# A change to a kernel

A Trainium2 kernel in Tile. Each change is traced through the code before it is run; then its result is given, and at the end why.

## The inputs

From the reference program:

~~~python
D_MODEL = 1024
BATCH = 1
SEQ = 512
DEPTH = 2
N_MIXERS = 2
D_PLE = 256
D_FF = 2816
RMS_EPS = 1e-6
SSD_EXPAND = 2
SSD_D_INNER = SSD_EXPAND * D_MODEL
SSD_HEAD_DIM = 64
SSD_HEADS = SSD_D_INNER // SSD_HEAD_DIM
SSD_GROUPS = 8
SSD_D_STATE = 128
SSD_CONV = 5
SSD_CHUNK = 128
SSD_BC = SSD_GROUPS * SSD_D_STATE
SSD_CONV_DIM = SSD_D_INNER + 4 * SSD_BC
SSD_IN_DIM = SSD_D_INNER + SSD_CONV_DIM + 2 * SSD_HEADS
GRID_W = 64
NA_HEAD_DIM = 64
NA_HEADS = D_MODEL // NA_HEAD_DIM
NA_WIN_ROWS = 8
NA_WIN_COLS = 16
NA_QBLOCK_COLS = 16
NA_KBLOCK_COLS = NA_QBLOCK_COLS + NA_WIN_COLS
NA_RPB_ROWS = 2 * NA_WIN_ROWS - 1
NA_RPB_COLS = 2 * NA_WIN_COLS - 1
N_SSD_LAYERS = (DEPTH + 1) // 2
N_NA_LAYERS = DEPTH // 2
kernel_name = "bidir_hybrid_ssd_natten_macaron"
~~~

The reference program's inputs, by name, type and shape:

~~~text
x: float32 [1, 512, 1024]
p: float32 [2, 1, 512, 256]
ffn1_norm: float32 [2, 1024]
ffn1_w_gu: float32 [2, 1024, 5632]
ffn1_w_down: float32 [2, 2816, 1024]
mix_norm: float32 [2, 1024]
ffn2_norm: float32 [2, 1024]
ffn2_w_gu: float32 [2, 1024, 5632]
ffn2_w_down: float32 [2, 2816, 1024]
ple_norm: float32 [2, 1024]
ple_w_gate: float32 [2, 1024, 1024]
ple_w_proj: float32 [2, 256, 1024]
ple_post_norm: float32 [2, 1024]
ssd_w_in: float32 [1, 1024, 8256]
ssd_conv_w: float32 [1, 5, 6144]
ssd_conv_b: float32 [1, 6144]
ssd_dt_bias: float32 [1, 2, 32]
ssd_a_log: float32 [1, 2, 32]
ssd_d: float32 [1, 32]
ssd_norm: float32 [1, 2048]
ssd_w_out: float32 [1, 2048, 1024]
na_w_qkv: float32 [1, 1024, 3072]
na_q_norm: float32 [1, 64]
na_k_norm: float32 [1, 64]
na_rpb: float32 [1, 16, 15, 31]
na_w_out: float32 [1, 1024, 1024]
~~~

## The kernel

This version passes the check below. Parts that the changes do not touch are left out, as marked.

~~~python
from contextlib import ExitStack
import concourse.bass as bass
import concourse.tile as tile
from concourse import mybir
from concourse._compat import with_exitstack
F32 = mybir.dt.float32
F32R = mybir.dt.float32r
I32 = mybir.dt.int32
AF = mybir.ActivationFunctionType
ALU = mybir.AluOpType
AX = mybir.AxisListType
P = 128
T = 512
D = 1024
KD = D // P
DEPTH = 2
FF = 2816
NF = FF // P
FIRST = ((0, 6), (6, 10), (10, 14), (14, 18), (18, 22))
OTHERS = ((0, 4), (4, 8), (8, 12), (12, 16), (16, 22))
HT = T // 2
EPS = 1e-6
NH = 32
NG = 8
NC = T // P
NEG = -1.0e30
SCRATCH = 1024
FILL = 12288 - 10016
C_G1, C_GM, C_G2, C_GP, C_GQ = 0, 16, 32, 48, 64
C_SN = 80
C_D = 96
C_CW = 112
C_CB = 352
C_DTB, C_NQ, C_NK = 400, 401, 402
C_N = 403
M_LE, M_GE, M_GT, M_LT, M_ID, M_BLK, M_SEL = 0, 128, 256, 384, 512, 640, 768
M_N = 896
KC0 = (0, 8, 24, 32)
VAR = (0, 1, 1, 2)
TURN = (0, 3, 1, 4, 5, 2, 6)
def ffn_order(chunks):
# ... lines 42 to 45 left out
    for c in range(1, len(chunks)):
        a, b = chunks[c]
        blocks = [(p, i) for p in range(a // 2, b // 2) for i in TURN]
        begun = d = 4 if c == 1 else 0
        for n, (p, i) in enumerate(blocks):
            yield "block", p, i
            while d < KD and (d - begun + 1) * len(blocks) <= (KD - begun) * (n + 1):
# ... lines 53 to 58 left out
def trunk(ctx, tc, A, out):
    nc = tc.nc
    v, s, g, te, sy = nc.vector, nc.scalar, nc.gpsimd, nc.tensor, nc.sync
    cp = ctx.enter_context(tc.tile_pool(name="cp", bufs=1))
    sp = ctx.enter_context(tc.tile_pool(name="sp", bufs=12))
    fp = ctx.enter_context(tc.tile_pool(name="fp", bufs=1))
    v.memset(fp.tile([P, FILL // 4], F32, name="fill")[:, :1], 0.0)
    wp = ctx.enter_context(tc.tile_pool(name="wp", bufs=4))
    bp = ctx.enter_context(tc.tile_pool(name="bp", bufs=1))
    ps = ctx.enter_context(tc.tile_pool(name="ps", bufs=2, space=bass.MemoryType.PSUM))
    dp = ctx.enter_context(tc.tile_pool(name="dp", bufs=1, space=bass.MemoryType.DRAM))
    uid = [0]
    def nm(t):
        uid[0] += 1
        return f"{t}{uid[0]}"
    def sm(shape, dt=F32):
        return sp.tile([P] + list(shape), dt, name=nm("sm"), tag="sm", bufs=12)
    def slot(tag, bufs):
        return lambda dt=F32: bp.tile([P, T], dt, name=nm(tag), tag=tag, bufs=bufs)
    hs, t2, sc, sq = slot("hs", 8), slot("t2", 7), slot("sc", 15), slot("sq", 4)
    def md(dt=F32):
        return bp.tile([P, 2, T], dt, name=nm("md"), tag="md", bufs=24)
    def xa(dt=F32R):
        return md(dt)
    def rt(dt=F32):
        return bp.tile([P, T], dt, name=nm("rt"), tag="rt", bufs=3)
    def bank(tag, bufs):
        return ps.tile([P, T], F32, name=nm("ps"), tag=tag, bufs=bufs)
    mm_bank = lambda: bank("mm", 5)
    px_bank = lambda: bank("px", 3)
    cst = cp.tile([P, C_N], F32, name="cst")
    h = [hs() for _ in range(KD)]
    msk = cp.tile([P, M_N], F32, name="msk")
    ones_d = cp.tile([P, P], F32, name="ones_d")
    v.memset(ones_d, 1.0 / D)
    mean = {}
    for scale in (1.0, 4.0, 0.5):
        mean[scale] = cp.tile([P, P], F32R, name=f"mean{len(mean)}")
        s.mul(out=mean[scale], in_=ones_d, mul=scale)
    idle = ps.tile([P, T], F32, name="idle", tag="px", bufs=3)
    for _ in range(14):
        te.matmul(out=idle[:, :P], lhsT=ones_d, rhs=ones_d, start=True, stop=True)
    warm = cp.tile([P, 1], F32, name="warm")
    ident = msk[:, M_ID:M_ID + P]
    def col(i):
        return cst[:, i:i + 1]
    def park(k):
        hd = dp.tile([P, T], F32, name=nm("hd"))
        sy.dma_start(out=hd, in_=h[k])
        h[k] = None
        return hd
    def fetch(k, hd):
        h[k] = hs()
        sy.dma_start(out=h[k], in_=hd)
    stop = A.get("stage", 4 * DEPTH)
    def plan():
        for i in range(stop):
            l, w = divmod(i, 4)
            if w in (0, 2):
                gu, gw, dn = [A[f"w_{x}{2 * l + w // 2}"] for x in ("gu", "gw", "dn")]
                chunks = FIRST if i == 0 else OTHERS
                plain = chunks[0][1]
                def ahead(p, i_):
                    if i_ == 0:
                        yield "g", [gw[p - plain // 2, x, y] for x, y in ((1, 0), (0, 0), (1, 1), (0, 1))]
                    yield "s", (p, i_)
                for what, *a in ffn_order(chunks):
                    if what == "plain":
                        for x in range(2):
                            yield "u", gu[a[0], x]
                            if 2 * a[0] + x == (6 if i == 0 else 3):
                                for n in range(3):
                                    yield from ahead(plain // 2, n)
                    elif what == "block":
                        yield "o", a
                        if a[1] in TURN[4:] and a[0] < NF // 2 - 1:
                            yield from ahead(a[0] + 1, TURN.index(a[1]) - 4)
                    elif what in ("down", "pair"):
                        b = chunks[a[0]]
                        for d in range(a[1], a[1] + 1 + (what == "pair")):
                            yield "u", dn[d, :, b[0] * P:b[1] * P]
                    elif w == 2:
                        for n in range(2):
                            yield "u", A["w_proj"][l, n]
            elif w == 3:
                for n in range(KD):
                    yield "u", A["w_gate"][l, n]
            elif l % 2 == 0:
                for n in range(65):
                    yield "u", A["w_in"][n]
                for x in range(2):
                    for d in range(KD):
                        yield "u", A["w_out"][d, :, x * 1024:(x + 1) * 1024]
            else:
                for n in range(24):
                    yield "u", A["w_qkv"][n]
                for d in range(KD):
                    yield "u", A["w_ao"][d]
    todo = list(plan())
    loads = [x for what, a in todo if what in "gu"
             for x in (zip(a, ("wr", "wr", "md", "md")) if what == "g" else [(a, "wr")])]
    todo = iter(todo)
    raws, ready, splits, group, blocks = [], [], [], [], {}
    waiting = {"wr": 0, "md": 0}
    def load_unit():
        src, tag = loads.pop(0)
        raw = wp.tile([P, 1024], F32, name=nm("wr"), tag="wr", bufs=4) if tag == "wr" else wide()
        n = src.shape[-1]
        sy.dma_start(out=raw[:, :n], in_=src)
        raws.append((raw, n, tag))
        waiting[tag] += 1
    def take():
        if not raws:
            load_unit()
        raw, n, tag = raws.pop(0)
        waiting[tag] -= 1
        return raw, n
    def top_up():
        while loads and waiting[loads[0][1]] < {"wr": 3, "md": 2}[loads[0][1]]:
            load_unit()
    def split_raw(raw, n):
        hi = wp.tile([P, 1024], F32R, name=nm("wh"), tag="wh", bufs=3)
        splits.append(s.copy(out=hi[:, :n], in_=raw[:, :n]))
        lo = wp.tile([P, 1024], F32R, name=nm("wl"), tag="wl", bufs=3)
        split_raw.low = v.tensor_sub(out=lo[:, :n], in0=raw[:, :n], in1=hi[:, :n])
        ready.append((hi, lo))
    def wide():
        return md().rearrange("p a b -> p (a b)")
    def prep_next():
        item = next(todo, None)
        if item is None:
            return False
        what, a = item
        if what == "u":
            split_raw(*take())
        elif what == "g":
            group[:] = [take()[0] for _ in range(4)]
        elif what == "s":
            p, i = a
            a21, a11, a22, a12 = group
            with tc.issue_after(split_raw.low.ins):
                if i == 0:
                    blocks[p] = {0: a11, 2: a21, 3: wide(), 4: a12, 6: a22}
                    v.tensor_add(out=blocks[p][3], in0=a21, in1=a22)
                elif i == 1:
                    blocks[p][1] = blocks[p][5] = wide()
                    v.tensor_sub(out=blocks[p][1], in0=blocks[p][3], in1=a11)
                else:
                    v.tensor_sub(out=a21, in0=a11, in1=a21)
        else:
            p, i = a
            if i == 5:
                form_fifth(p)
            split_raw(blocks[p][i], 1024)
            if i == 1:
                unformed.add(p)
        top_up()
        return True
    unformed = set()
    def form_fifth(p):
        if p in unformed:
            unformed.discard(p)
            b = blocks[p]
            v.tensor_sub(out=b[5], in0=b[4], in1=b[5])
    def unit(last=False):
        while (not last or not ready) and len(ready) < 3 and prep_next():
            pass
        return ready.pop(0)
    def ahead(norm):
        with tc.issue_after(norm.ss.last.ins):
            for _ in range(4):
                prep_next()
    def part(xp, x, cols):
        return xp[x][:, cols] if isinstance(xp, tuple) else xp[:, x, cols]
    def gemm(pt, w, pairs, first=True, last=True, off=0, cols=slice(0, T), behind=False):
        hi, lo = w
        n = len(pairs)
        for k, xp in enumerate(pairs):
            sl = slice((off + k) * P, (off + k + 1) * P)
            m = te.matmul(out=pt, lhsT=hi[:, sl], rhs=part(xp, 0, cols), start=first and k == 0, stop=False)
            if behind and k == 0:
                tc.keep_in_program_order(m)
            te.matmul(out=pt, lhsT=hi[:, sl], rhs=part(xp, 1, cols), start=False, stop=False)
            gemm.last = te.matmul(out=pt, lhsT=lo[:, sl], rhs=part(xp, 0, cols), start=False,
                                  stop=last and k == n - 1)
    def side_by_side(pts, pairs, mid=None, at=4, then=None):
        ws = [unit() for _ in pts]
        k = len(pairs) - 1
        for pt, w in zip(pts, ws):
            c = min(at, k) if mid and pt is pts[-1] else k
            gemm(pt, w, pairs[:c], last=False)
            if mid and pt is pts[-1] and at <= k:
                mid()
            if then and c < k:
                gemm(pt, w, pairs[c:c + 1], first=False, last=False, off=c)
                then()
                c += 1
            if c < k:
                gemm(pt, w, pairs[c:k], first=False, last=False, off=c)
        for pt, w in zip(pts, ws):
            gemm(pt, w, pairs[k:], first=False, off=k)
        if mid and at > k:
            mid()
    def split(dst, src, gain):
        if gain is None:
            cast = s.copy(out=dst[:, 0, :], in_=src)
            split.low = v.tensor_sub(out=dst[:, 1, :], in0=src, in1=dst[:, 0, :])
        else:
            cast = s.activation(out=dst[:, 0, :], in_=src, func=AF.Copy, scale=gain)
            split.low = v.scalar_tensor_tensor(out=dst[:, 1, :], in0=src, scalar=gain, in1=dst[:, 0, :],
                                               op0=ALU.mult, op1=ALU.subtract)
        return cast
    def newton_rsqrt(m, y, a):
        v.tensor_scalar(out=y.bitcast(I32), in0=m.bitcast(I32), scalar1=1, scalar2=None, op0=ALU.arith_shift_right)
        v.tensor_scalar(out=y.bitcast(I32), in0=y.bitcast(I32), scalar1=-1, scalar2=0x5F3759DF,
                        op0=ALU.mult, op1=ALU.add)
        for _ in range(3):
            v.tensor_mul(out=a, in0=y, in1=y)
            v.scalar_tensor_tensor(out=a, in0=a, scalar=-0.5, in1=m, op0=ALU.mult, op1=ALU.mult)
            last = v.scalar_tensor_tensor(out=y, in0=a, scalar=1.5, in1=y, op0=ALU.add, op1=ALU.mult)
        return last
    def seeded_rsqrt(m, y, a):
        s.activation(out=y, in_=m, func=AF.Ln)
        s.activation(out=y, in_=y, func=AF.Exp, scale=-0.5)
        s.activation(out=a, in_=y, func=AF.Square)
        v.scalar_tensor_tensor(out=a, in0=a, scalar=-0.5, in1=m, op0=ALU.mult, op1=ALU.mult)
        v.scalar_tensor_tensor(out=y, in0=a, scalar=1.5, in1=y, op0=ALU.add, op1=ALU.mult)
    class SumSq:
        def __init__(self):
            self.acc = None
        def add(self, src, fast=False):
            q = sq()
            s.activation(out=q, in_=src, func=AF.Square)
            if self.acc is None:
                self.acc = q
            else:
                (v if fast else g).tensor_add(out=self.acc, in0=self.acc, in1=q)
        def begin(self, scale=1.0, eps=EPS, behind=None):
            self.scale, self.hi, self.lo = scale, sq(F32R), rt(F32R)
            cast = s.copy(out=self.hi, in_=self.acc)
            with tc.issue_after((behind or cast).ins):
                s.preload_act_table_set("natural_log_exp_and_others")
            self.last = v.scalar_tensor_tensor(out=self.lo, in0=self.acc, scalar=eps * D / (scale * P), in1=self.hi,
                                               op0=ALU.add, op1=ALU.subtract)
        def spread(self, follows=None):
            pt = px_bank()
            for k, x in enumerate((self.hi, self.lo)):
                te.matmul(out=pt, lhsT=mean[self.scale], rhs=x, start=k == 0, stop=k == 1)
            y, a = rt(), self.acc
            s.activation(out=y, in_=pt, func=AF.Ln)
            s.activation(out=y, in_=y, func=AF.Exp, scale=-0.5)
            square = s.activation(out=a, in_=y, func=AF.Square)
            if follows is not None:
                with tc.issue_after(square.ins):
                    s.preload_act_table(follows)
            v.scalar_tensor_tensor(out=a, in0=a, scalar=-0.5, in1=pt, op0=ALU.mult, op1=ALU.mult)
            v.scalar_tensor_tensor(out=y, in0=a, scalar=1.5, in1=y, op0=ALU.add, op1=ALU.mult)
            self.y = y
        def end(self):
            return self.y
    class Norm:
        def __init__(self, gain, alloc=xa):
            self.gain = gain
            self.alloc = alloc
            self.ss = SumSq()
            self.pairs = []
        def prep(self, k, count=True):
            pr = self.alloc()
            self.last_cast = split(pr, h[k], col(self.gain + k))
            self.pairs.append(pr)
            if count:
                self.count(k)
        def count(self, k, fast=False):
            self.ss.add(h[k], fast=fast or k == KD - 1)
        def begin(self, half=False):
            if half:
                self.ss.begin(4.0, 4.0 * EPS)
            else:
                self.ss.begin()
        def spread(self, follows):
            self.ss.spread(follows)
        def end(self):
            return self.ss.end()
    def ffn(norm, nxt, between=None, first=None, at=4):
        R = [None]
        mids = {}
        held = []
        def mid():
            norm.begin()
            ahead(norm)
# ... lines 349 to 382 left out
        def activate(f, pg, pu):
            gm = t2()
            v.tensor_mul(out=gm, in0=pg, in1=R[0])
            s.activation(out=gm, in_=gm, func=AF.Silu)
            um = t2()
            v.tensor_mul(out=um, in0=pu, in1=R[0])
            v.tensor_mul(out=um, in0=um, in1=gm)
            m = md(F32R)
            split(m, um, None)
            mids[f] = m
        xs = [[None] * 4 for _ in range(7)]
        spare = []
        def sc_r():
            return bp.tile([P, T], F32R, name=nm("sc"), tag="sc", bufs=15)
# ... lines 397 to 419 left out
            def room():
                if kk < 3:
                    return sc_r(), sc_r()
                m = md(F32R)
                return m[:, 0, :], m[:, 1, :]
# ... lines 425 to 432 left out
        def block(p, i):
# ... lines 434 to 458 left out
            def whole(to, more=False):
                half = [to[:, j * HT:(j + 1) * HT] for j in range(2)]
                for j, o in enumerate(half):
                    if more:
                        first = v.tensor_add(out=o, in0=pt[j][:, HT:], in1=o)
                    else:
                        first = s.copy(out=o, in_=pt[j][:, HT:])
                for j, o in enumerate(half):
                    with tc.issue_after(first.ins):
                        whole.last = v.tensor_add(out=o, in0=pt[j][:, :HT], in1=o)
            if i in (0, 1):
# ... lines 470 to 473 left out
                if i == 0:
                    with tc.issue_after(whole.last.ins):
                        form_fifth(p)
            elif i == 3:
                k["q"] = t2()
                s.copy(out=k["q"], in_=pt[0])
            elif i in (5, 4):
                to = "u" if i == 5 else "s"
                v.tensor_add(out=k[to], in0=pt[0], in1=k[to])
                s.activation(out=k[to], in_=k[to], func=AF.Silu)
            elif i == 2:
                whole(k["q"], True)
                v.tensor_mul(out=k["q"], in0=k["q"], in1=k["u"])
                k["hl"] = md(F32R), md(F32R)
                for j in range(2):
                    mids[2 * p + j] = tuple(y[:, j, :] for y in k["hl"])
                halve(k["hl"], k["q"], slice(HT, T))
            else:
                w = t2()
                whole(w)
                v.tensor_mul(out=k["s"], in0=w, in1=k["s"])
                halve(k["hl"], k["s"], slice(0, HT))
        def halve(hl, x, c):
            x = x.rearrange("p (j t) -> p j t", j=2)
            s.copy(out=hl[0][:, :, c], in_=x)
            v.tensor_sub(out=hl[1][:, :, c], in0=x, in1=hl[0][:, :, c])
        made, left, owed = None, [0, 1, 2, 3], []
        chunks = FIRST if first else OTHERS
        for what, *a in ffn_order(chunks):
            if what == "plain":
                if left and R[0] is not None:
                    sums(left.pop(0))
                gate_up(a[0])
            elif what == "block":
                if between and a in ([chunks[-1][0] // 2, 0], [NF // 2 - 1, 4]):
                    next(between)
# ... lines 510 to 513 left out
                owed = []
            elif what == "between":
                made = between and next(between)
            else:
                c, d = a
                last = c == len(chunks) - 1
                mine = [mids[f] for f in range(*chunks[c])]
                if what == "pair":
                    pts = [(mm_bank if d else px_bank)() for _ in range(2)]
                    side_by_side(pts, mine)
                    owed += [(d, pts[0]), (d + 1, pts[1])]
                    continue
                pt = mm_bank() if last else px_bank()
                gemm(pt, unit(last and d == KD - 1), mine)
                v.scalar_tensor_tensor(out=h[d], in0=pt, scalar=0.5, in1=h[d], op0=ALU.mult, op1=ALU.add)
                if last:
# ... lines 530 to 533 left out
    def ple_proj(l):
# ... lines 535 to 547 left out
        for n in range(KD):
            if n % 4 == 0:
                w = unit()
            pt = mm_bank()
            gemm(pt, w, prs, off=2 * (n % 4))
            if n % 2 == 0:
                cur = xa(F32)
            dst = cur[:, n % 2, :]
            s.copy(out=dst, in_=pt)
            ss.add(dst)
            pp.append(dst)
        def finish():
            r3 = ss.end()
            for n in range(KD):
                pp[n] = (pp[n], r3)
        yield pp, (lambda: ss.begin(4.0, 4.0 * EPS)), ss.spread, finish
    def ple(l, norm, pp, nxt):
        halves = (slice(0, T // 2), slice(T // 2, T))
        def gate(n, pt, R, cs):
            if isinstance(pp[n], tuple):
                p_, r3 = pp[n]
                tc.keep_in_program_order(
                    v.scalar_tensor_tensor(out=p_, in0=p_, scalar=col(C_GQ + 8 * l + n), in1=r3, op0=ALU.mult,
                                           op1=ALU.mult))
                pp[n] = p_
            u = t2()[:, cs]
            v.tensor_mul(out=u, in0=pt, in1=R[:, cs])
            s.activation(out=u, in_=u, func=AF.Tanh)
            v.scalar_tensor_tensor(out=u, in0=u, scalar=1.0, in1=pp[n][:, cs], op0=ALU.add, op1=ALU.mult)
            v.tensor_add(out=h[n][:, cs], in0=h[n][:, cs], in1=u)
        R = None
        for n in range(KD):
            if n == KD - 1 and nxt is done:
                w = unit()
                for x, cs in enumerate(halves):
                    pt = mm_bank()
                    gemm(pt[:, cs], w, norm.pairs, cols=cs)
                    gate(n, pt[:, cs], R, cs)
                    (sy, s)[x].dma_start(out=out[:, n, cs], in_=h[n][:, cs])
                continue
            pt = mm_bank()
            w = unit(n == KD - 1)
            c = 1 if n == 1 else KD
            gemm(pt, w, norm.pairs[:c], last=c == KD, behind=n == 0)
            if n == 1:
                norm.spread(AF.Tanh)
                gemm(pt, w, norm.pairs[c:], first=False, off=c)
            if n == 0:
                norm.begin(half=True)
                held = pt
                continue
            if n == 1:
                R = norm.end()
                gate(0, held, R, slice(0, T))
                nxt(0)
            for cs in ((slice(0, T),) if n < KD - 1 else halves):
                gate(n, pt[:, cs], R, cs)
            nxt(n)
    def ssd(norm, nxt):
        ccw = cp.tile([P, 288], F32, name="ccw")
        v.tensor_scalar(out=ccw, in0=cst[:, C_CW:C_CW + 288], scalar1=0.5, scalar2=None, op0=ALU.mult)
        ea = cp.tile([P, 64], F32, name="ea")
        sy.dma_start(out=ea, in_=A["alog"].to_broadcast([P, 64]))
        ones_t = cp.tile([P, P], F32, name="ones_t")
        v.memset(ones_t, 1.0)
        hk = list(h)
        hd = [park(k) for k in range(KD)]
        ptd = mm_bank()
        gemm(ptd, unit(), norm.pairs)
        norm.begin()
        pt0, w0 = mm_bank(), unit()
        gemm(pt0, w0, norm.pairs[:1], last=False)
        norm.spread(None)
        tc.keep_in_program_order(s.activation(out=ea, in_=ea, func=AF.Exp))
        R = norm.end()
        gemm(pt0, w0, norm.pairs[1:], first=False, off=1)
        keep = md()
        dtk = keep[:, 0, :].rearrange("p (c k) -> p c k", c=NC)
        cum = keep[:, 1, :256].rearrange("p (d c h) -> p d c h", d=2, c=NC)
        dte = keep[:, 1, 256:].rearrange("p (d c h) -> p d c h", d=2, c=NC)
        cdec = cp.tile([P, 3, 2, 32], F32, name="cdec")
        crow = dp.tile([2, NH, T], F32, name="crow")
        vrow = dp.tile([2, NH, T], F32, name="vrow")
        zf = t2()
        v.tensor_mul(out=zf[:64], in0=ptd[:64], in1=R[:64])
        s.activation(out=zf[:64], in_=zf[:64], func=AF.Identity, bias=cst[:64, C_DTB:C_DTB + 1])
        xn = []
        for k in range(KD):
            t = t2()
            v.scalar_tensor_tensor(out=t, in0=hk[k], scalar=col(norm.gain + k), in1=R, op0=ALU.mult, op1=ALU.mult)
            xn.append(md(F32R))
            split(xn[k], t, None)
            if k == 5:
                prep_next()
        def steps():
            c4 = lambda ap: ap.rearrange("p (c k) -> p c k", c=NC)
            pt = px_bank()
            for c in range(NC):
                te.transpose(out=pt[:, c * 64:(c + 1) * 64], in_=zf[:64, c * P:(c + 1) * P], identity=ident[:64, :64])
            z, e, q, acc = [sc()[:, :256] for _ in range(4)]
            s.copy(out=z, in_=pt[:, :256])
            v.scalar_tensor_tensor(out=e, in0=z, scalar=-1.0, in1=z, op0=ALU.mult, op1=ALU.max)
            s.activation(out=e, in_=e, func=AF.Exp, scale=-1.0)
            v.tensor_scalar(out=q, in0=e, scalar1=2.0, scalar2=None, op0=ALU.add)
            v.reciprocal(out=q, in_=q)
            g.tensor_mul(out=e, in0=e, in1=q)
            g.tensor_mul(out=q, in0=e, in1=e)
            v.tensor_scalar(out=acc, in0=q, scalar1=1.0 / 15, scalar2=None, op0=ALU.mult)
            for i in (13, 11, 9, 7, 5, 3):
                v.scalar_tensor_tensor(out=acc, in0=acc, scalar=1.0 / i, in1=q, op0=ALU.add, op1=ALU.mult)
            v.scalar_tensor_tensor(out=acc, in0=acc, scalar=1.0, in1=e, op0=ALU.add, op1=ALU.mult)
            v.tensor_scalar(out=z, in0=z, scalar1=0.0, scalar2=None, op0=ALU.max)
            v.scalar_tensor_tensor(out=dtk[:, :, :64], in0=c4(acc), scalar=2.0, in1=c4(z), op0=ALU.mult, op1=ALU.add)
            v.tensor_scalar(out=dtk[:, :, 64:], in0=dtk[:, :, :64], scalar1=1.0e-37, scalar2=None, op0=ALU.max)
            steps.log = s.activation(out=dtk[:, :, 64:], in_=dtk[:, :, 64:], func=AF.Ln)
            da = c4(q)
            v.scalar_tensor_tensor(out=da, in0=dtk[:, :, :64], scalar=-1.0,
                                   in1=ea.unsqueeze(1).to_broadcast([P, NC, 64]), op0=ALU.mult, op1=ALU.mult)
            yield
            pc = px_bank()
            for i, (mk, o) in enumerate(((M_LE, 0), (M_GE, 32), (M_GT, 0), (M_LT, 32))):
                te.matmul(out=pc[:, i * P:(i + 1) * P], lhsT=msk[:, mk:mk + P], rhs=da[:, :, o:o + 32],
                          start=True, stop=True)
            s.copy(out=keep[:, 1, :256], in_=pc[:, :256])
            s.activation(out=keep[:, 1, 256:], in_=pc[:, 256:], func=AF.Exp)
            pz = px_bank()
            te.matmul(out=pz[:, :256], lhsT=ones_t, rhs=da, start=True, stop=True)
            for st in range(3):
                for dr in range(2):
                    c = st if dr == 0 else 3 - st
                    s.activation(out=cdec[:, st, dr, :], in_=pz[:, c * 64 + dr * 32:c * 64 + dr * 32 + 32], func=AF.Exp)
            v.tensor_mul(out=dte, in0=dte, in1=dtk[:, :, :64].rearrange("p c (d h) -> p d c h", d=2))
            pr = px_bank()
            rowt = sc()
            for dr in range(2):
                te.transpose(out=pr[:, dr * P:(dr + 1) * P], in_=keep[:, 1, dr * P:(dr + 1) * P], identity=ident)
            s.copy(out=rowt[:, :256], in_=pr[:, :256])
            s.activation(out=rowt[:, 256:], in_=pr[:, :256], func=AF.Exp)
            def lines(to, x):
                for c in range(NC):
                    sy.dma_start(out=to[:, :, cs(c)].rearrange("d h t -> h d t"),
                                 in_=rowt[c * 32:(c + 1) * 32, x:x + 256].rearrange("h (d t) -> h d t", d=2))
            lines(crow, 0)
            yield
            lines(vrow, 256)
            yield
        ydram = dp.tile([16, P, T], F32, name="ydram")
        ss = SumSq()
        def conv(src, ct, dst, after=None):
            a = t2()
            w = lambda j: ccw[:, j * 48 + ct:j * 48 + ct + 1]
            conv.tap = s.activation(out=a, in_=src, func=AF.Identity, scale=w(2), bias=ccw[:, 240 + ct:241 + ct])
            if after:
                with tc.issue_after(conv.tap.ins):
# ... lines 702 to 707 left out
            def close():
                th = t2()
                with tc.issue_after(steps.log.ins):
                    tanhs.append(s.activation(out=th, in_=a, func=AF.Tanh))
                v.scalar_tensor_tensor(out=dst, in0=th, scalar=1.0, in1=a, op0=ALU.add, op1=ALU.mult)
            return close
        tanhs = []
        def project(gi):
# ... lines 716 to 719 left out
            for i in range(8):
                raw = gi == 0 and i < 3
                if gi == 0 and i == 0:
                    pt = pt0
                else:
                    pt, w = mm_bank(), unit()
                    c = 6 if gi == 0 and i == 6 else KD
                    gemm(pt, w, (norm.pairs if raw else xn)[:c], last=c == KD)
                    if c < KD:
                        with tc.issue_after(gemm.last.ins):
                            next(sizes)
                        gemm(pt, w, xn[c:], first=False, off=c)
                if gi > 1 and i == 0:
                    yield
                if i < 6:
                    if raw:
                        xb = t2()
                        v.tensor_mul(out=xb, in0=pt, in1=R)
# ... lines 738 to 745 left out
                if i > 5:
                    th = t2()
                    s.activation(out=th, in_=pt, func=AF.Tanh, scale=0.5)
                    v.scalar_tensor_tensor(out=zt[:, i - 6, :], in0=th, scalar=1.0, in1=pt, op0=ALU.add, op1=ALU.mult)
                yield bt, ct_, xt, zt
        def bc4(ap):
            return ap.unsqueeze(2).to_broadcast([P, 4, 64])
        def f4(ap):
            return ap.rearrange("p (a b) -> p a b", a=4)
        cs = lambda c: slice(c * P, (c + 1) * P)
        def expo(gi, j):
            hd, dr = 4 * gi + j // 2, j % 2
            cb = hs()
            sy.dma_start(out=cb, in_=crow[dr, hd:hd + 1, :].to_broadcast([P, T]))
            e = sc()
            for c in range(NC):
                s.activation(out=e[:, cs(c)], in_=cb[:, cs(c)], func=AF.Relu, scale=-1.0,
                             bias=cum[:, dr, c, hd:hd + 1])
            for c in range(NC):
                s.activation(out=e[:, cs(c)], in_=e[:, cs(c)], func=AF.Exp, scale=-1.0,
                             bias=dtk[:, c, 64 + dr * 32 + hd:65 + dr * 32 + hd])
            return e
        def spaced(j):
            with tc.issue_after(conv.tap.ins):
                return expo(0, j)
        def scan(gi, bt, ct_, xt, zt, e0):
            h0 = 4 * gi
            es = list(e0)
            def need(n):
                while len(es) <= min(7, n + (gi == 0)):
                    es.append(spaced(len(es)) if gi == 0 else expo(gi, len(es)))
            def masked(j):
                g.tensor_mul(out=es[j], in0=es[j], in1=cbm[j % 2])
                if j % 2:
                    g.tensor_add(out=es[j - 1], in0=es[j - 1], in1=es[j])
            tok = []
            for c in range(NC):
                pt = px_bank() if c % 2 == 0 else mm_bank()
                srcs = [xt[:, 0], xt[:, 1]] + [bt[:, dr] for dr in range(2) if c != 3 - 3 * dr]
                w_ = P * len(srcs)
                for i, src in enumerate(srcs):
                    te.transpose(out=pt[:, cs(i)], in_=src[:, cs(c)], identity=ident)
                if c % 2 == 0:
                    tk = md()
                copied[:] = [s.copy(out=tk[:, c % 2, :w_], in_=pt[:, :w_])]
                tok.append(tk[:, c % 2, :])
            if gi == NG - 1:
# ... lines 793 to 849 left out
            def within(j):
                pd = px_bank()
                for c in range(NC):
                    for hh in range(2):
                        o = (2 * j + hh) * 64
                        te.matmul(out=pd[hh * 64:(hh + 1) * 64, cs(c)], lhsT=tok[c][:, o:o + 64],
                                  rhs=es[4 * j + 2 * hh][:, cs(c)], start=c == 0, stop=c == NC - 1)
                y = sc()
                v.scalar_tensor_tensor(out=y, in0=xt[:, j, :], scalar=col(C_D + 2 * gi + j), in1=pd,
                                       op0=ALU.mult, op1=ALU.add)
                return y
# ... lines 861 to 882 left out
                def finish():
                    v.tensor_mul(out=y, in0=y, in1=zt[:, j, :])
                    ss.add(y)
                    if gi == NG - 1:
                        late.append(y)
                    else:
                        sy.dma_start(out=ydram[2 * gi + j], in_=y)
# ... lines 890 to 920 left out
        def row(k, pr):
            if k in rows:
                return rows.pop(k)
            yt = pr[:, 1, :].bitcast(F32)
            sy.dma_start(out=yt, in_=ydram[k])
            return yt
        def early_rows():
            for k in range(6):
                rows[k] = t2()
                sy.dma_start(out=rows[k], in_=ydram[k])
            for k in (6, 7):
                held_[k] = md(F32R)
                rows[k] = row(k, held_[k])
        def later_rows():
            for k in range(8, 14):
                rows[k] = t2()
                sy.dma_start(out=rows[k], in_=ydram[k])
        held_, row_cast, casts = {}, [], {}
        copied = []
        def pairs_of(ks):
            res = []
            for k in ks:
                pr = held_.pop(k) if k in held_ else md(F32R)
                yt = row(k, pr) if k < 14 else late[k - 14]
                cast = casts[k] = split(pr, yt, col(C_SN + k))
                if k < 6:
                    row_cast[:] = [cast, split.low]
                res.append(pr)
            return res
# ... lines 950 to 974 left out
        def count(gi, i):
            if gi == NG - 1:
                return 1
            if gi:
                return int(0 < i < 7)
            return (0, 0, 1, 1, 1, 1, 2, 1)[i]
        before = None
# ... lines 982 to 1041 left out
    def attention(norm, nxt):
        hd = [park(k) for k in range(KD)]
        gqk = cp.tile([P, 1], F32, name="gqk")
        v.scalar_tensor_tensor(out=gqk, in0=col(C_NQ), scalar=0.125, in1=col(C_NK), op0=ALU.mult, op1=ALU.mult)
        kz, stacked = [], {}
        R = None
        sel_ = sc(F32R)
        sel = sel_[:, :P]
        s.copy(out=sel, in_=msk[:, M_SEL:M_SEL + P])
        def stack(src, a):
            kt = md(F32R)
            for x in range(2):
                sy.dma_start(out=kt[x * 64:(x + 1) * 64].bitcast(F32), in_=src[a * 64:(a + 1) * 64])
            return kt
        unlaid = []
        def lay(j, kn):
            if j < 2:
                stacked[j] = [stack(kn.bitcast(F32), a) for a in range(2)]
            else:
                kz[j] = dp.tile([P, 2, T], F32, name=nm("kd"))
                sy.dma_start(out=kz[j], in_=kn.bitcast(F32))
        def keys(js):
            nonlocal R
            raw, sq_, wait = [], [], []
            for j in js:
                if j == 7:
                    yield
                if j == 0:
                    pts = [mm_bank(), mm_bank()]
                    side_by_side(pts, norm.pairs, norm.begin, 7)
                    wait += enumerate(pts)
                if j < 2:
                    continue
                pt = mm_bank()
                if j == 2:
                    w = unit()
                    norm.spread(None)
                    R = norm.end()
# ... lines 1080 to 1107 left out
            rkd = dp.tile([8, T], F32, name=nm("rkd"))
# ... lines 1109 to 1130 left out
        row_factor = cp.tile([P, NC], F32, name="row_factor")
        def turn_factor():
            pr = px_bank()
            for c in range(NC):
                te.transpose(out=pr[:, c * 64:(c + 1) * 64], in_=R[:64, c * P:(c + 1) * P], identity=ident[:64, :64])
            s.copy(out=row_factor, in_=pr[:, :256].rearrange("p (c k) -> p c k", c=NC)[:, :, 0])
# ... lines 1137 to 1150 left out
        def half_gemm(pt, w, half):
            gemm(pt, w, norm.pairs[4 * half:4 * half + 4], first=half == 0, last=half == 1, off=4 * half,
                 behind=True)
        def project(j):
# ... lines 1155 to 1168 left out
            qs = [bp.tile([P, T], F32R, name=nm("hs"), tag="hs", bufs=8) for _ in range(2)]
# ... lines 1170 to 1172 left out
            for a in range(2):
                r_ = slice(a * 64, (a + 1) * 64)
                qt = bp.tile([P, T], F32R, name=nm("hs"), tag="hs", bufs=8)
# ... lines 1176 to 1207 left out
        def attend(j):
            bias, qk, rq = made.pop(j)
            st, pT = {}, {}
            def scores(bs):
                pscore = [px_bank() for _ in range(2)]
                for n, b in enumerate(bs):
                    for (qt, kt), p in zip(qk, pscore):
                        for y in range(2):
                            te.matmul(out=p[:, n * 256:(n + 1) * 256], lhsT=qt[:, b * P:(b + 1) * P],
                                      rhs=kt[:, y, KC0[b] * 8:KC0[b] * 8 + 256], start=y == 0 and n == 0,
                                      stop=y == 1 and n == 1)
                for n, b in enumerate(bs):
                    soften(b, [p[:, n * 256:(n + 1) * 256] for p in pscore])
# ... lines 1221 to 1240 left out
            def turn(b):
                pp = (px_bank, mm_bank)[b % 2]()
                x = st.pop(b)
                for i in range(4):
                    te.transpose(out=pp[:, i * P:(i + 1) * P], in_=x[:, i * P:(i + 1) * P], identity=ident)
                y = pT[b] = sc()
                s.copy(out=y, in_=pp)
            def weigh(po):
                vk = by_token[j // 2]
                for b in (3, 0, 2, 1):
                    y = pT.pop(b)
                    for u in range(2):
                        for a in range(2):
                            i = 2 * a + u
                            te.matmul(out=po[a * 64:(a + 1) * 64, b * P:(b + 1) * P],
                                      lhsT=vk[b][u][:, (j % 2) * P + a * 64:(j % 2) * P + (a + 1) * 64],
                                      rhs=y[:, i * P:(i + 1) * P], start=b == 3 and u == 0, stop=b == 1 and u == 1)
# ... lines 1258 to 1265 left out
            if j % 2 == 0:
                yield
            po = mm_bank()
            weigh(po)
            op = opr[j] = md(F32R)
# ... lines 1271 to 1273 left out
        def out_start():
            for d in range(4):
                pt, w = mm_bank(), unit()
                gemm(pt, w, opr[:3], last=False, behind=True)
                yield
                gemm(pt, w, opr[3:6], first=False, last=False, off=3, behind=True)
                outs.append((pt, w))
                yield
# ... lines 1282 to 1290 left out
        for j in range(9):
            beside = project(j) if j < 8 else out_start()
            for n, _ in enumerate(beside):
                due = (j, n) == (0, 1) or n in (1, 3) and 0 < j < 6 and (j, n) != (5, 3)
                if due and (j, n) != (1, 1):
# ... lines 1296 to 1305 left out
        for d in range(KD):
            if d < 4:
                pt, w = outs[d]
                gemm(pt, w, opr[6:], first=False, off=6)
            else:
                pt = mm_bank()
                gemm(pt, unit(d == KD - 1), opr)
            fetch(d, hd[d])
            v.tensor_add(out=h[d], in0=pt, in1=h[d])
            nxt(d)
    done = lambda d: sy.dma_start(out=out[:, d, :], in_=h[d])
    gains = [c + 8 * l for l in range(DEPTH) for c in (C_G1, C_GM, C_G2, C_GP)]
    n = Norm(C_G1)
    begun = [(loads.pop(0)[0], wp.tile([P, 1024], F32, name=nm("wr"), tag="wr", bufs=4)) +
             tuple(md(F32R).rearrange("p a b -> p (a b)") for _ in range(2)) for _ in range(4)]
    s.dma_start(out=cst[:, :C_GM], in_=A["cst"][:, :C_GM])
    s.activation(out=warm, in_=ones_d[:, 0:1], func=AF.Silu)
    for _ in begun:
        next(todo)
    def half(x):
        return slice(512 * x, 512 * x + 512)
    def bring(u, x):
        sy.dma_start(out=begun[u][1][:, half(x)], in_=begun[u][0][:, half(x)])
    def cut(u, x):
        src, raw, hi, lo = begun[u]
        cast = s.copy(out=hi[:, half(x)], in_=raw[:, half(x)])
        v.tensor_sub(out=lo[:, half(x)], in0=raw[:, half(x)], in1=hi[:, half(x)])
        return cast
    order = (0, (0, 0), (1, 0), 1, (2, 0), (3, 0), 2, 3, (0, 1), (1, 1), 4, 5, (2, 1), (3, 1), 6, 7)
    for o in order:
        if isinstance(o, int):
            sy.dma_start(out=h[o], in_=A["x"][:, o, :])
        else:
            bring(*o)
    top_up()
    sy.dma_start(out=cst[:, C_GM:], in_=A["cst"][:, C_GM:])
    sy.dma_start(out=msk, in_=A["msk"])
    for o in order:
        if isinstance(o, int):
            n.prep(o, False)
        else:
            last_cut = cut(*o)
    def first(pts, pairs):
        done_ = [0] * 4
        here, cut_ = 0, [0] * 4
        for o in order:
            if isinstance(o, int):
                here = o + 1
            else:
                cut_[o[0]] += 1
            for u in range(4):
                while done_[u] < min(here, 4 * cut_[u]):
                    k = done_[u]
                    gemm(pts[u], begun[u][2:], pairs[k:k + 1], first=k == 0, last=k == KD - 1, off=k)
                    done_[u] += 1
        prep_next()
        with tc.issue_after(splits[-1].ins):
            for k in range(KD):
                n.count(k, True)
        while len(ready) < 3:
            prep_next()
    for i in range(stop):
        l, w = divmod(i, 4)
        last = i == stop - 1
        m = None if last else Norm(gains[i + 1], (lambda: md(F32R)) if w == 2 else xa)
        nxt = done if last else m.prep
        if w == 0:
            ffn(n, nxt, first=first if i == 0 else None, at=8)
        elif w == 1:
            (ssd if l % 2 == 0 else attention)(n, nxt)
        elif w == 2:
            pp = ffn(n, nxt, ple_proj(l))
        else:
            ple(l, n, pp, nxt)
        n = m
def prepare(inp):
    import numpy as np
    def units(w):
        k, n = w.shape[0] // P, w.shape[1] // P
        return w.reshape(k, P, n, P).transpose(2, 1, 0, 3).reshape(n, P, k * P)
    f = {k: np.asarray(a) for k, a in inp.items()}
    o = {}
    o["x"] = f["x"][0].T.reshape(KD, P, T).transpose(1, 0, 2)
    p = f["p"][:, 0].reshape(DEPTH, 8, 64, 2, P)
    o["p"] = p.transpose(0, 4, 3, 2, 1).reshape(DEPTH, P, 2, T)
    for i in (1, 2):
        gu = f[f"ffn{i}_w_gu"]
        for l in range(DEPTH):
            k = 2 * l + i - 1
            plain = (OTHERS if k else FIRST)[0][1]
            g_ = units(gu[l]).reshape(2, NF, P, 1024).transpose(1, 0, 2, 3)
            o[f"w_gu{k}"] = g_[:plain]
            gw = g_[plain:].reshape((NF - plain) // 2, 2, 2, P, 2, 512).transpose(0, 2, 4, 3, 1, 5)
            o[f"w_gw{k}"] = gw.reshape((NF - plain) // 2, 2, 2, P, 1024)
            o[f"w_dn{k}"] = units(f[f"ffn{i}_w_down"][l])
    o["w_gate"] = np.stack([units(f["ple_w_gate"][l]) for l in range(DEPTH)])
    o["w_proj"] = np.stack([units(f["ple_w_proj"][l]).reshape(2, 4, P, 256).transpose(0, 2, 1, 3).reshape(2, P, 1024)
                            for l in range(DEPTH)])
    wi = f["ssd_w_in"][0]
    wi = units(np.concatenate([wi, np.zeros((D, 64), wi.dtype)], 1))
    order = [64]
    for gi in range(NG):
        order += [32 + gi, 48 + gi, 40 + gi, 56 + gi, 16 + 2 * gi, 17 + 2 * gi, 2 * gi, 2 * gi + 1]
    o["w_in"] = wi[order]
    o["w_out"] = units(f["ssd_w_out"][0])
    wq = units(f["na_w_qkv"][0])
    order = list(range(8, 16))
    wv = f["na_w_qkv"][0][:, 2 * D:].reshape(2, 4, P, 4, 256).transpose(3, 0, 2, 1, 4).reshape(8, P, 4 * 256)
    wq = np.concatenate([wq[:16], wv])
    for j in range(8):
        order += [j, 16 + j]
    o["w_qkv"] = wq[order]
    o["w_ao"] = units(f["na_w_out"][0])
    cst = np.zeros((P, C_N), np.float32)
    cols = lambda a: a.reshape(-1, P).T
    for l in range(DEPTH):
        for c, nme in ((C_G1, "ffn1_norm"), (C_GM, "mix_norm"), (C_G2, "ffn2_norm"), (C_GP, "ple_norm"),
                       (C_GQ, "ple_post_norm")):
            cst[:, c + 8 * l:c + 8 * l + 8] = cols(f[nme][l])
    cst[:, C_SN:C_SN + 16] = cols(f["ssd_norm"][0])
    cst[:, C_D:C_D + 16] = cols(np.repeat(f["ssd_d"][0], 64))
    for j in range(5):
        cst[:, C_CW + 48 * j:C_CW + 48 * (j + 1)] = cols(f["ssd_conv_w"][0, j])
    cst[:, C_CB:C_CB + 48] = cols(f["ssd_conv_b"][0])
    cst[:64, C_DTB] = f["ssd_dt_bias"][0].reshape(-1)
    cst[:, C_NQ] = np.concatenate([f["na_q_norm"][0]] * 2)
    cst[:, C_NK] = np.concatenate([f["na_k_norm"][0]] * 2)
    o["cst"] = cst
    o["alog"] = f["ssd_a_log"][0].reshape(1, 64)
    i = np.arange(P)
    msk = np.zeros((P, M_N), np.float32)
    msk[:, M_LE:M_LE + P] = i[:, None] <= i
    msk[:, M_GE:M_GE + P] = i[:, None] >= i
    msk[:, M_GT:M_GT + P] = i[:, None] > i
    msk[:, M_LT:M_LT + P] = i[:, None] < i
    msk[:, M_ID:M_ID + P] = i[:, None] == i
    msk[:, M_BLK:M_BLK + P] = (i[:, None] // 64 == i // 64) / 64.0
    for j in range(8):
        for a in range(2):
            msk[a * 64:(a + 1) * 64, M_SEL + 16 * j + 2 * j + a] = 1.0 / 64
    o["msk"] = msk
    rpb = f["na_rpb"][0]
    qi, r, kj, kr = np.ix_(np.arange(16), np.arange(8), np.arange(32), np.arange(8))
    b = np.full((16, 3, 16, 8, 32, 8), NEG, np.float32)
    for var, blk in ((0, 0), (1, 1), (2, 3)):
        qc, kc = 16 * blk + qi, KC0[blk] + kj
        w0 = np.clip(qc - 8, 0, 48)
        ok = np.broadcast_to((kc >= w0) & (kc < w0 + 16), (16, 8, 32, 8))
        rr = np.broadcast_to(kr - r + 7, ok.shape)
        cr = np.broadcast_to(np.clip(kc - qc + 15, 0, 30), ok.shape)
        b[:, var][:, ok] = rpb[:, rr[ok], cr[ok]]
    o["bias"] = b.reshape(8, 2, 3, P, 256).transpose(0, 3, 1, 2, 4).reshape(8, P, 6, 256)
    return {k: np.ascontiguousarray(a) for k, a in o.items()}
def kernel(**inputs):
    import numpy as np
    import concourse.bacc as bacc
    from concourse.bass_utils import run_bass_kernel_spmd
    arrays = {f"in_{k}_dram": a for k, a in prepare(inputs).items()}
    nc = bacc.Bacc("TRN2", target_bir_lowering=False, num_devices=1, dynamic_dma_scratch_size=SCRATCH)
    A = {k[3:-5]: nc.dram_tensor(k, a.shape, mybir.dt.from_np(a.dtype), kind="ExternalInput").ap()
         for k, a in arrays.items()}
    out = nc.dram_tensor("out_0_dram", (P, KD, T), F32, kind="ExternalOutput").ap()
    with tile.TileContext(nc) as tc:
        trunk(tc, A, out)
    r = run_bass_kernel_spmd(nc, [arrays], core_ids=[0])
    y = np.asarray(r.results[0]["out_0_dram"])
    return np.ascontiguousarray(y.reshape(P, KD, 64, 8).transpose(3, 2, 1, 0).reshape(1, T, D))
~~~

## The check

Each version is built for the chip and then run in the instruction-level simulator with its race detector on. The run must end, and the outputs must be finite and agree with the reference within bounds. A version can fail by a data race, a semaphore race, a deadlock, NaN or inf, wrong values, a read of memory that it has not written, or a refusal by the build. The simulator fills memory that was never written with NaN and refuses most reads of bytes that still belong to an earlier tile. Tile gives a tile its slot at its first write; tiles of one tag take their slots in the order in which the code first writes them, while other ready work may be reordered; a deadlock over slots is found when the kernel is built.

## Change 1, to the kernel above

~~~diff
--- before.py
+++ after.py
@@ -145,7 +145,7 @@
                     yield "u", A["w_gate"][l, n]
             elif l % 2 == 0:
                 for n in range(65):
-                    yield "u", A["w_in"][n]
+                    yield "n" if n == 1 else "u", A["w_in"][n]
                 for x in range(2):
                     for d in range(KD):
                         yield "u", A["w_out"][d, :, x * 1024:(x + 1) * 1024]
@@ -155,7 +155,7 @@
                 for d in range(KD):
                     yield "u", A["w_ao"][d]
     todo = list(plan())
-    loads = [x for what, a in todo if what in "gu"
+    loads = [x for what, a in todo if what in "gun"
              for x in (zip(a, ("wr", "wr", "md", "md")) if what == "g" else [(a, "wr")])]
     todo = iter(todo)
     raws, ready, splits, group, blocks = [], [], [], [], {}
@@ -191,6 +191,14 @@
         what, a = item
         if what == "u":
             split_raw(*take())
+        elif what == "n":
+            raw, _ = take()
+            scaled = wp.tile([P, 1024], F32, name=nm("wh"), tag="wh", bufs=3)
+            for k in range(KD):
+                sl = slice(k * P, k * P + 64)
+                scale_ = s.activation(out=scaled[:, sl], in_=raw[:, sl], func=AF.Copy, scale=col(C_GM + k))
+            splits.append(scale_)
+            ready.append((scaled, scaled))
         elif what == "g":
             group[:] = [take()[0] for _ in range(4)]
         elif what == "s":
@@ -612,15 +620,22 @@
         v.memset(ones_t, 1.0)
         hk = list(h)
         hd = [park(k) for k in range(KD)]
-        ptd = mm_bank()
-        gemm(ptd, unit(), norm.pairs)
+        pt0 = mm_bank()
+        gemm(pt0, unit(), norm.pairs)
         norm.begin()
-        pt0, w0 = mm_bank(), unit()
-        gemm(pt0, w0, norm.pairs[:1], last=False)
+        ptd, wd = mm_bank(), unit()
+        pds = [ptd[x * 64:(x + 1) * 64, :T // 2] for x in range(2)]
+        toks = [slice(x * (T // 2), (x + 1) * (T // 2)) for x in range(2)]
+        def narrow(ks):
+            for k in ks:
+                sl = slice(k * P, k * P + 64)
+                for o, cols in zip(pds, toks):
+                    te.matmul(out=o, lhsT=wd[0][:, sl], rhs=hk[k][:, cols], start=k == 0, stop=k == KD - 1)
+        narrow(range(2))
         norm.spread(None)
         tc.keep_in_program_order(s.activation(out=ea, in_=ea, func=AF.Exp))
         R = norm.end()
-        gemm(pt0, w0, norm.pairs[1:], first=False, off=1)
+        narrow(range(2, KD))
         keep = md()
         dtk = keep[:, 0, :].rearrange("p (c k) -> p c k", c=NC)
         cum = keep[:, 1, :256].rearrange("p (d c h) -> p d c h", d=2, c=NC)
@@ -629,8 +644,9 @@
         crow = dp.tile([2, NH, T], F32, name="crow")
         vrow = dp.tile([2, NH, T], F32, name="vrow")
         zf = t2()
-        v.tensor_mul(out=zf[:64], in0=ptd[:64], in1=R[:64])
-        s.activation(out=zf[:64], in_=zf[:64], func=AF.Identity, bias=cst[:64, C_DTB:C_DTB + 1])
+        for x, (o, cols) in enumerate(zip(pds, toks)):
+            v.tensor_mul(out=zf[x * 64:(x + 1) * 64, :T // 2], in0=o, in1=R[x * 64:(x + 1) * 64, cols])
+        s.activation(out=zf[:, :T // 2], in_=zf[:, :T // 2], func=AF.Identity, bias=cst[:, C_DTB:C_DTB + 1])
         xn = []
         for k in range(KD):
             t = t2()
@@ -642,10 +658,11 @@
         def steps():
             c4 = lambda ap: ap.rearrange("p (c k) -> p c k", c=NC)
             pt = px_bank()
-            for c in range(NC):
-                te.transpose(out=pt[:, c * 64:(c + 1) * 64], in_=zf[:64, c * P:(c + 1) * P], identity=ident[:64, :64])
+            for x in range(2):
+                te.transpose(out=pt[:, x * P:(x + 1) * P], in_=zf[:, x * P:(x + 1) * P], identity=ident)
             z, e, q, acc = [sc()[:, :256] for _ in range(4)]
-            s.copy(out=z, in_=pt[:, :256])
+            s.copy(out=z.rearrange("p (y x k) -> p x y k", y=2, x=2),
+                   in_=pt[:, :256].rearrange("p (x y k) -> p x y k", x=2, y=2))
             v.scalar_tensor_tensor(out=e, in0=z, scalar=-1.0, in1=z, op0=ALU.mult, op1=ALU.max)
             s.activation(out=e, in_=e, func=AF.Exp, scale=-1.0)
             v.tensor_scalar(out=q, in0=e, scalar1=2.0, scalar2=None, op0=ALU.add)
@@ -1406,6 +1423,7 @@
     order = [64]
     for gi in range(NG):
         order += [32 + gi, 48 + gi, 40 + gi, 56 + gi, 16 + 2 * gi, 17 + 2 * gi, 2 * gi, 2 * gi + 1]
+    order[:2] = order[1::-1]
     o["w_in"] = wi[order]
     o["w_out"] = units(f["ssd_w_out"][0])
     wq = units(f["na_w_qkv"][0])
@@ -1427,7 +1445,7 @@
     for j in range(5):
         cst[:, C_CW + 48 * j:C_CW + 48 * (j + 1)] = cols(f["ssd_conv_w"][0, j])
     cst[:, C_CB:C_CB + 48] = cols(f["ssd_conv_b"][0])
-    cst[:64, C_DTB] = f["ssd_dt_bias"][0].reshape(-1)
+    cst[:, C_DTB] = np.concatenate([f["ssd_dt_bias"][0].reshape(-1)] * 2)
     cst[:, C_NQ] = np.concatenate([f["na_q_norm"][0]] * 2)
     cst[:, C_NK] = np.concatenate([f["na_k_norm"][0]] * 2)
     o["cst"] = cst
~~~

### Trace

1. The diff, hunk by hunk.
   - `plan()`: item `A["w_in"][1]` gets the kind `"n"` in place of `"u"`.
   - `loads`: the filter string becomes `"gun"`; tag `wr` for the new kind.
   - `prep_next`: a new branch fills a `wh` tile, F32 [128, 1024], eight 64-column strips, scaled by `col(C_GM + k)`; no `wl` tile.
   - `ssd` start: `pt0` now has the first unit and a whole `gemm`; `ptd` (tag `mm`) takes the second unit through `narrow`, two 64-partition by 256-column regions.
   - `zf`: now 128 partitions by 256 columns; the bias reads all 128 rows.
   - `steps`: two 128x128 transposes and a permuting copy into `z`.
   - `prepare`: the first two entries of `order` are exchanged; `C_DTB` is filled on 128 rows.

2. Queue items. `yield "n" if n == 1 else "u", A["w_in"][n]` parses as a tuple whose first member is the conditional, so trips n=0, 1, 2, 64 give u, n, u, u. The kinds in `todo` are u, n, g, s, o. `what in "gun"` takes g, u, n and leaves s and o out, so `loads` has one DMA for each `take()`. Item n goes through `else [(a, "wr")]`, and its branch calls `take()` once. The first four `next(todo)` calls still meet the first ffn's plain units. Load and take order agree to the end.

3. Which weight is which? `order` starts `[64, 32, 48, ...]`; `order[1::-1]` is `[32, 64]`, giving `[32, 64, 48, ...]`, 65 entries still. Unit 32 goes to `pt0`, used by `project` with gi=0, i=0 as before. Unit 64 is the padded last block: SSD_IN_DIM is 8256 = 64*128 + 64, so its first 64 output columns are dt and the rest zeros. Strip `k*128 .. k*128+64` holds these for input block k. Correct.

4. Who writes `scaled` before it is read? Trips k=0, 3, 7 write columns 0..63, 384..447, 896..959. `narrow` reads `wd[0][:, sl]` with the same `sl`. The unwritten strips 64..127 are never an operand, and `gemm` is never given this pair. `wd[0]` is `scaled`, since `unit()` pops in order: first call item 0, second item n. `cst[:, C_GM:]` was loaded long before. The gain column fits: row p of block k carries `cst[p, C_GM + k]`, and for i=1 the norm's gain is `gains[1] = C_GM`. The old code scaled h by it; scaling the weight gives the same product.

5. Slots of `wh`, three of them. At the first `unit()` up to three are ready; one leaves and its gemm is traced entirely. The second `unit()` refills, writing a tile that waits for the release of item 0's `wh`, whose readers are all traced. `wd` stays out until `narrow(range(2, KD))`, and the next `prep_next()` comes only at k == 5 of the `xn` loop, after that. Tag `wl` is used one time less, which frees rather than holds. No cycle: the copy on ScalarE waits for PE work that needs only `norm.pairs` and earlier splits.

6. Neighbours on ScalarE. The eight strip scalings use `AF.Copy` with a [P,1] scale, as `split` does. The Trainium skill on ScalarE says cheap functions such as copy are in every set, so the preload of `natural_log_exp_and_others` in `norm.begin` does not matter to them, wherever they land. `splits.append(scale_)` matters only to `splits[-1]` in `first`, which ran earlier. `split_raw.low` keeps an earlier instruction, and the later `issue_after` uses are in ffns with many splits between.

7. Matmul operands. `lhsT` is F32 [128, 64], `rhs` is `hk[k][:, cols]`, F32 [128, 256]; dtypes agree, since `scaled` is allocated F32 and not F32R. The output is [64, 256] at partitions 0 and 64 of one bank: 1024 bytes of columns, inside a bank. K is 128 and the column tiles are 0 and 64. `within` writes `pd[hh * 64:(hh + 1) * 64, ...]` with the same kind of F32 operands, so the form is one that the build handles.

8. Do the two groups open in one bank clear each other? k=0: start on rows 0..63 (quadrants 0, 1), then start on rows 64..127 (quadrants 2, 3). The Trainium skill on PSUM gives the zero region as the bank times the quadrants written, so they are disjoint. k=1 adds on each. Then `norm.spread` writes a `px` bank, not this one. k=2..7 add, with stop at 7. Different column tiles of one bank may be written together by the same page; no row tiles are involved, as K is full.

9. Are the `hk` tiles still alive? `park` only sends them out by DMA and drops `h[k]`; no write touches them. Their slots are next asked for by `cb = hs()` in `expo`, traced after `narrow` and after the `xn` loop's reads. The Tile dependency on release covers the new PE reads. The old writer of `h[k]` is the ffn's VectorE update, a tracked read-after-write.

10. Banks of tag `mm`. The order changes from ptd, pt0 to pt0, ptd. Is a five-deep ring closed by `pt0` living longer? `ptd` is read by the two multiplies for `zf`; `pt0` by `project` at i=0. The next `mm` tiles are i=1, 2, 3 of the project, and a sixth tile at i=4 is traced after `pt0`'s reader `v.tensor_mul(out=xb, in0=pt, in1=R)`. No hold-up. The middle lines of `project` and the driver at the end of `ssd` are left out; the change touches neither, and `w0` is not named in the printed remainder.

11. `zf`. For x=0: rows 0..63, tokens 0..255, `R[0:64, 0:256]`. For x=1: rows 64..127, tokens 256..511, `R[64:128, 256:512]`. R comes from a constant [128, 128] stationary, so each row is equal. Each multiply has one PSUM input and one SBUF input, same start partition. The Identity activation reads `zf[:, :256]`, all written, and the bias column is now `dt_bias` twice, 64 + 64 rows; the old width of 64 would have left zeros above. That hunk is present.

12. Transposes. Block x puts token t of columns x*128.. on partition t, with output column x*128 + y*64 + k, where y is the half. The absolute token is y*256 + x*128 + t, so chunk c = 2y + x. The old column was c*64 + k = y*128 + x*64 + k. The copy reads `(x y k) -> x y k` and writes `(y x k) -> x y k`. Test y=1, x=0, k=3: source 67, target 131; c=2 wants 131. Test y=0, x=1: source 131, target 67; c=1 wants 67. Three free dimensions plus partition fit an operand. All 256 columns of `z` are written, and `ident` is the whole 128 square.

13. `norm` timing. `norm.begin()` still follows the first gemm, `spread` follows two k trips rather than one third of a gemm, and `ea`'s Exp remains after it in program order. The scaling of `scaled` is traced before that Exp, so keeping the order adds no cycle. `pt0` is now complete before `R`; its consumer multiplies by R later, as before. Full F32 products for dt lose nothing against the two-part F32R product.

14. Weighing. No fault is found in item order, dtypes, banks, halves or lifetimes. The riskiest new access is the pair of accumulations in one `ptd` bank; it is closed by `pds = [ptd[x * 64:(x + 1) * 64, :T // 2] for x in range(2)]`, which keeps them on separate quadrants. The permuting copy is the next, closed by the numbers of step 12. The forecast is that the version passes.

Verdict before the run: it passes the check (chance of passing: 90 in 100).

### Result

The version passed the check.

## Why change 1 passed

A near version failed with a data race:

~~~text
PsumBankConflict: PSUM bank conflict (core 0): PE WRITE(ps604_3549) and the earlier PE WRITE(ps604_3549) both use PSUM bank 2, partitions 0-31, and nothing orders them: the earlier instruction is PE instruction #1988 and engine PE is only synchronized with PE instructions through #1962. PSUM collision: two Tensor Engine matmuls from different row tiles (stationary operands at SBUF partitions 0 and 64, tiling mode 64x128) write the same PSUM bank quadrant (partitions 0-127 and 0-127) without ordering. The PE array runs different row tiles of one tiling mode concurrently; on trn2 this is NRT error 1004 (PSUM_COLLISION) at 4 or more fp32 columns per matmul and silently wrong sums at 1-2 columns [cut]
~~~

From that version to this one:

~~~diff
--- before.py
+++ after.py
@@ -659,9 +659,9 @@
             c4 = lambda ap: ap.rearrange("p (c k) -> p c k", c=NC)
             pt = px_bank()
-            for c in range(NC):
-                te.transpose(out=pt[:, c * 64:(c + 1) * 64], in_=zf[c // 2 * 64:c // 2 * 64 + 64, c % 2 * P:(c % 2 + 1) * P],
-                             identity=ident[c // 2 * 64:c // 2 * 64 + 64, c // 2 * 64:c // 2 * 64 + 64])
+            for x in range(2):
+                te.transpose(out=pt[:, x * P:(x + 1) * P], in_=zf[:, x * P:(x + 1) * P], identity=ident)
             z, e, q, acc = [sc()[:, :256] for _ in range(4)]
-            s.copy(out=z, in_=pt[:, :256])
+            s.copy(out=z.rearrange("p (y x k) -> p x y k", y=2, x=2),
+                   in_=pt[:, :256].rearrange("p (x y k) -> p x y k", x=2, y=2))
             v.scalar_tensor_tensor(out=e, in0=z, scalar=-1.0, in1=z, op0=ALU.mult, op1=ALU.max)
             s.activation(out=e, in_=e, func=AF.Exp, scale=-1.0)
~~~

The easiest place to break was `steps`. `zf` now holds tokens 256 to 511 on partitions 64 to 127, and everything must be turned into one `px` bank. The line `te.transpose(out=pt[:, x * P:(x + 1) * P], in_=zf[:, x * P:(x + 1) * P], identity=ident)` reads all 128 partitions, so both transposes use the whole row range and no two row tiles exist. The permuting copy into `z` then restores chunk order c = 2y + x.

The near version transposed `zf[c // 2 * 64:c // 2 * 64 + 64, ...]`: c = 0, 1 from partition 0 and c = 2, 3 from partition 64, all into `pt`. Its message reports stationary operands at partitions 0 and 64, tiling mode 64x128, writing one bank on partitions 0-127. It names no source line, but only those lines differ, so they are very likely the pair.

The deciding rule is in the message and in the Trainium skill on PSUM: different row tiles of one tiling mode may not write one bank quadrant at once, even at disjoint columns. The kernel before the change read only `zf[:64, ...]`, a single row tile. In `narrow`, K is 128 and the outputs start at 0 and 64, which are column tiles. The skill allows those to share a bank on disjoint partitions.

The trace in hindsight. The forecast was right. Step 12 decided the values and step 8 the `ptd` bank. Step 12 checked the transposes for layout only; it quoted the full 128 square but never asked about row tiles in `pt`, the risk that the near version met. Step 14 therefore named `ptd` and the permuting copy as the riskiest accesses and left the row tiles out. Step 13 is false in "rather than one third of a gemm": `norm.pairs[:1]` is one of eight blocks, 3 of 24 matmuls. The result settles the column-tile sharing in step 8 and the slot and bank order in steps 5 and 10 for the simulator; the chip was not run. Step 10 leans on left-out lines of `project`, as it says.

To carry over. When data is folded onto partitions 64 to 127 to fill the array, check each later matmul or transpose that reads the halves separately: with K of 64 they are different row tiles, and unordered writes of one tiling mode into one PSUM bank and quadrant collide even at disjoint columns.
